# A change to a kernel

A Trainium2 kernel in Tile for eight cores. Each change is traced through the code before it is run; then its result is given, and at the end why.

## The inputs

From the reference program:

~~~python
D_MODEL = 1024
BATCH = 1
SEQ = 2048
DEPTH = 1
HEAD_DIM = 64
W_A = D_MODEL // 4
W_B = D_MODEL // 2
W_C = D_MODEL // 4
NH_A = W_A // HEAD_DIM
NH_B = W_B // HEAD_DIM
NG_C = 4
G_C = W_C // NG_C
N_HEADS_TOTAL = NH_A + NH_B + W_C // HEAD_DIM
MIX_WIDTH = W_A + W_B + W_C
IN_COLS = 2 * W_A + 3 * W_B + W_C
CHUNK = 128
SB_BLOCK = 128
POOL_WINDOWS = (2, 4, 8, 16)
D_FF = ((8 * D_MODEL // 3) + 127) // 128 * 128
CONV_WIDTH = 3
EPS = 1e-6
kernel_name = "hybrid_sgu_stickbreak_pool_convffn"
_drawn_inputs = setup_float32
def setup_float32(seed: int = 0) -> dict:
    key = jax.random.key(0)
    ks = jax.random.split(key, 16)
    f32 = jnp.float32
    def nrm(k, shape, scale):
        return jax.random.normal(k, shape, f32) * scale
    return {
        "x": nrm(ks[0], (BATCH, SEQ, D_MODEL), 1.0),
        "norm1_g": 1.0 + nrm(ks[1], (DEPTH, D_MODEL), 0.05),
        "w_in": nrm(ks[2], (DEPTH, D_MODEL, IN_COLS), D_MODEL ** -0.5),
        "sgu_norm_g": 1.0 + nrm(ks[3], (DEPTH, W_A), 0.05),
        "sgu_w": nrm(ks[4], (DEPTH, NH_A, CHUNK, CHUNK), 0.05),
        "sgu_b": 1.0 + nrm(ks[5], (DEPTH, NH_A, CHUNK), 0.05),
        "pool_w": nrm(ks[6], (DEPTH, NG_C, G_C, G_C), G_C ** -0.5),
        "pool_scale": 1.0 + nrm(ks[7], (DEPTH, W_C), 0.05),
        "mix_norm_g": 1.0 + nrm(ks[8], (DEPTH, MIX_WIDTH), 0.05),
        "w_o": nrm(ks[9], (DEPTH, MIX_WIDTH, D_MODEL), MIX_WIDTH ** -0.5),
        "norm2_g": 1.0 + nrm(ks[10], (DEPTH, D_MODEL), 0.05),
        "w_up": nrm(ks[11], (DEPTH, D_MODEL, 2 * D_FF), D_MODEL ** -0.5),
        "conv_w": nrm(ks[12], (DEPTH, CONV_WIDTH, 2 * D_FF), CONV_WIDTH ** -0.5),
        "conv_b": nrm(ks[13], (DEPTH, 2 * D_FF), 0.01),
        "w_down": nrm(ks[14], (DEPTH, D_FF, D_MODEL), D_FF ** -0.5),
        "final_g": 1.0 + nrm(ks[15], (D_MODEL,), 0.05),
    }
def setup_float32(seed=0):
    import zlib
    import numpy as np
    out = dict(_drawn_inputs(seed))
    spreads = {}
    factors = {'sgu_norm_g': 8.0, 'sgu_b': 7.794, 'pool_scale': 3.039, 'conv_b': 8.0}
    for name, (base, spread) in spreads.items():
        noise = np.random.default_rng([zlib.crc32(name.encode()), seed]).standard_normal(out[name].shape)
        drawn = base * np.exp(spread * noise) if base else spread * noise
        out[name] = __import__('jax').numpy.asarray(drawn.astype(out[name].dtype))
    for name, factor in factors.items():
        out[name] = (out[name] * factor).astype(out[name].dtype)
    return out
def setup_inputs():
    return {k: jnp.asarray(v).astype(jnp.bfloat16) for k, v in setup_float32(0).items()}
~~~

## The kernel

This version passes the check below.

~~~python
from concourse import mybir, bass
F32 = mybir.dt.float32
BF16 = mybir.dt.bfloat16
AF = mybir.ActivationFunctionType
ALU = mybir.AluOpType
AX = mybir.AxisListType
P = 128
GROUPS = [list(range(8))]
EPS = 1e-6
NF = 22
def input_shard_spec():
    return {}
def _after(tc, later, earlier, why):
    tc.add_manual_dep(
        later.ins,
        earlier.ins.name,
        mybir.DependencyInfo(mybir.DependencyClass.NoSync, mybir.DependencyReason.DATA),
        reason=why,
    )
def kernel(tc, ins, outs):
    nc = tc.nc
    mm = nc.tensor.matmul
    out = outs[0]
    x = ins["x"]
    pid_sp = nc.sync.partition_id()
    pid_v = nc.vector.partition_id()
    from contextlib import ExitStack
    with ExitStack() as es:
        const = es.enter_context(tc.sbuf_pool(name="const", bufs=1))
        wts = es.enter_context(tc.sbuf_pool(name="wts", bufs=1))
        act = es.enter_context(tc.sbuf_pool(name="act", bufs=1))
        small = es.enter_context(tc.sbuf_pool(name="small", bufs=1))
        work = es.enter_context(tc.sbuf_pool(name="work", bufs=2))
        pmm = es.enter_context(tc.psum_pool(name="pmm", bufs=2))
        attn_psum = ExitStack()
        psz = attn_psum.enter_context(tc.psum_pool(name="psz", bufs=2))
        pav = attn_psum.enter_context(tc.psum_pool(name="pav", bufs=2))
        reg = es.enter_context(tc.sbuf_pool(name="reg", bufs=1))
        es.enter_context(tc.manual_schedule(engines={mybir.EngineType.PE}))
        class Region:
            def __init__(self, at, end):
                self.at, self.end = at, end
            def tile(self, shape, dtype, name):
                n = 4 if dtype == F32 else 2
                for d in shape[1:]:
                    n *= d
                t = reg.tile(shape, dtype, name=name, offset=self.at)
                self.at += -(-n // 32) * 32
                assert self.at <= self.end, name
                return t
        SP_BYTES, ALL_BYTES, WO_BYTES = 34816, 34816 + 40960, 34816 + 40960 + 16384
        REG_BYTES = WO_BYTES + 16384
        win = Region(SP_BYTES, ALL_BYTES)
        early = Region(9216, SP_BYTES)
        def _sync(later, earlier):
            tc.add_manual_dep(
                later.ins,
                earlier.ins.name,
                mybir.DependencyInfo(mybir.DependencyClass.Sync, mybir.DependencyReason.DATA),
                reason="bulk loads keep out of the way of the exchanges",
            )
        front = ExitStack()
        front.enter_context(tc.manual_schedule(engines={mybir.EngineType.DVE, mybir.EngineType.Activation}))
        xb = [act.tile([P, 1024], BF16, name=f"x{b}") for b in range(2)]
        w_in = ins["w_in"]
        stage = Region(ALL_BYTES, WO_BYTES).tile([P, 8, 1024], BF16, name="stage")
        w_qk = win.tile([P, 8, 8, 128], BF16, name="w_qk")
        w_v = win.tile([P, 8, 512], BF16, name="w_v")
        w_a = win.tile([P, 8, 512], BF16, name="w_a")
        win.at = SP_BYTES + 34816
        w_p = win.tile([P, 8, 256], BF16, name="w_p")
        wi = w_in[0].rearrange("(k p) c -> p k c", p=P)
        send = [early.tile([P, 8, 192], BF16, name=f"send{b}") for b in range(2)]
        early.at = SP_BYTES - 5632
        hT_all = act.tile([P, 2, 8, P], BF16, name="hT", tag="hT")
        hT = [hT_all[:, b, :, :] for b in range(2)]
        rowsg = early.tile([P, P], BF16, name="rowsg")
        rows1 = early.tile([P, P], BF16, name="rows1")
        rows2 = early.tile([P, P], BF16, name="rows2")
        sguw = early.tile([P, 4, P], BF16, name="sguw")
        xh = early.tile([P, 1024], BF16, name="xh")
        hTh = act.tile([P, 8, P], BF16, name="hTh", tag="yT1")
        heat = Region(0, 9216).tile([P, 512], BF16, name="heat")
        nc.vector.memset(heat[:], 1.0)
        warm = pav.tile([P, 512], F32, name="warm", tag="av")
        def heating(n):
            for _ in range(n):
                mm(warm[:], heat[:, 0:128], heat[:], start=True, stop=True)
        heating(12)
        nc.vector.memset(rowsg[:], 0.0)
        nc.vector.memset(rows1[:], 0.0)
        nc.vector.memset(rows2[:], 0.0)
        nc.scalar.dma_start(out=rowsg[0:8, :], in_=ins["norm1_g"][0].rearrange("(k p) -> k p", p=P))
        def load_x(b):
            nc.sync.dma_start(out=xb[b][:], in_=x[0, bass.ds(pid_sp * 128 + 1024 * b, 128), :])
        load_x(0)
        for c in range(4):
            nc.sync.dma_start(out=stage[:, 2 * c:2 * c + 2, :], in_=wi[:, 2 * c:2 * c + 2, 512:1536])
            if c == 2:
                load_x(1)
        nc.gpsimd.memset(xh[:], 0.0)
        for c in range(2):
            nc.sync.dma_start(out=w_v[:, 4 * c:4 * c + 4, :], in_=wi[:, 4 * c:4 * c + 4, 1536:2048])
        for c in range(2):
            nc.sync.dma_start(out=w_a[:, 4 * c:4 * c + 4, :], in_=wi[:, 4 * c:4 * c + 4, 0:512])
        nc.sync.dma_start(out=xh[0:16, :], in_=x[0, bass.ds(((pid_sp + 15) & 15) * 128 + 112, 16), :])
        nc.sync.dma_start(out=xh[16:32, :], in_=x[0, bass.ds(pid_sp * 128 + 1008, 16), :])
        second = []
        def dma2(**kw):
            second.append(nc.sync.dma_start(**kw))
        cw = ins["conv_w"]
        dma2(out=rows1[8:16, :], in_=ins["norm2_g"][0].rearrange("(k p) -> k p", p=P))
        dma2(out=rows1[16:24, :], in_=ins["mix_norm_g"][0].rearrange("(k p) -> k p", p=P))
        dma2(out=rows1[24:28, :], in_=ins["sgu_b"][0])
        dma2(out=sguw[:], in_=ins["sgu_w"][0].rearrange("h t s -> t h s"))
        sgug = const.tile([P, 256], BF16, name="sgug")
        dma2(out=sgug[:], in_=ins["sgu_norm_g"][0].partition_broadcast(P))
        dma2(out=w_p[:], in_=wi[:, :, 2048:2304])
        pscale = const.tile([P, 256], BF16, name="pscale")
        dma2(out=pscale[:], in_=ins["pool_scale"][0].partition_broadcast(P))
        poolw = const.tile([P, 2, 64], BF16, name="poolw")
        for g in range(4):
            dma2(out=poolw[64 * (g % 2):64 * (g % 2) + 64, g // 2, :], in_=ins["pool_w"][0, g])
        dma2(out=rows1[28:72, :], in_=ins["conv_b"][0].rearrange("(k p) -> k p", p=P))
        dma2(out=rows1[72:116, :], in_=cw[0, 0].rearrange("(k p) -> k p", p=P))
        dma2(out=rows2[0:44, :], in_=cw[0, 1].rearrange("(k p) -> k p", p=P))
        dma2(out=rows2[44:88, :], in_=cw[0, 2].rearrange("(k p) -> k p", p=P))
        fing = const.tile([P, 1024], BF16, name="fing")
        dma2(out=fing[:], in_=ins["final_g"][:].partition_broadcast(P))
        wup_d = ins["w_up"][0].rearrange("(k p) c -> p k c", p=P)
        NG = 6
        w_up = []
        late = Region(SP_BYTES, ALL_BYTES)
        g2reg = Region(WO_BYTES, REG_BYTES)
        bulk = []
        def bulk_dma(out_, in_):
            d = nc.sync.dma_start(out=out_, in_=in_)
            if len(bulk) >= 2:
                _sync(d, bulk[-2])
            for g in gate:
                _sync(d, g)
            bulk.append(d)
        gate = []
        def hold(inst):
            gate[:] = [inst]
        def load_up(g):
            n = min(4, NF - 4 * g) * P
            pair = []
            for h in range(2):
                t = (wts if g < 2 else g2reg if g == 2 else late).tile([P, 8, n], BF16, name=f"wup{g}_{h}")
                for k in range(0, 8, 4):
                    bulk_dma(t[:, k:k + 4, :], wup_d[:, k:k + 4, 2816 * h + 512 * g:2816 * h + 512 * g + n])
                pair.append(t)
            w_up.append(pair)
        def select01(t, pattern, base, cm, op=ALU.is_ge, inv=0.0, src=1.0):
            nc.gpsimd.memset(t, src)
            nc.gpsimd.affine_select(out=t, in_=t, pattern=pattern, compare_op=op, fill=inv, base=base, channel_multiplier=cm)
        ident = const.tile([P, P], BF16, name="ident")
        select01(ident[:], [[1, P]], 0, -1, op=ALU.is_equal)
        shift = const.tile([P, P], BF16, name="shift")
        select01(shift[:], [[1, P]], -64, -1, op=ALU.is_equal)
        tri = const.tile([P, P], BF16, name="tri")
        select01(tri[:], [[-1, P]], 0, 1, src=-8.0)
        never = const.tile([P, P], BF16, name="never")
        select01(never[:], [[1, P]], 0, -1, op=ALU.is_gt, inv=-1e30, src=0.0)
        nhalf = const.tile([P, 8], F32, name="nhalf")
        nc.gpsimd.memset(nhalf[:], -0.5)
        idx8 = small.tile([P, 8], F32, name="idx8")
        nc.gpsimd.iota(idx8[:], pattern=[[1, 8]], base=0, channel_multiplier=0, allow_small_or_imprecise_dtypes=True)
        gv = const.tile([P, 8], F32, name="gv")
        tp = pmm.tile([P, P], BF16, name="tpv", tag="mm")
        nc.tensor.transpose(tp[:], rowsg[:], ident[:])
        nc.vector.tensor_copy(gv[:], tp[:, 0:8])
        g1 = gv[:]
        def rms_scale(src, name):
            scr = work.tile([P, 1024], BF16, name="scr", tag="scr", bufs=1)
            ss = small.tile([P, 1], F32, name=f"ss_{name}")
            nc.scalar.activation(scr[:], src, AF.Square, scale=1.0 / 32, accum_out=ss[:])
            ms = small.tile([P, 1], F32, name=f"ms_{name}")
            nc.vector.tensor_scalar(ms[:], ss[:], EPS, None, ALU.add)
            rs = small.tile([P, 1], F32, name=f"rs_{name}")
            nc.gpsimd.tensor_tensor(rs[:], ms[:], nhalf[:, 0:1], ALU.pow)
            return rs
        def transpose_scale(src, dst, g, n=P, parts=(0, 1)):
            for c in parts:
                tp = pmm.tile([P, 4, P], BF16, name="tp", tag="mm")
                for k in range(4):
                    nc.tensor.transpose(tp[:, k, :], src[:, 512 * c + P * k:512 * c + P * k + P], ident[:])
                last = nc.vector.tensor_tensor(dst[:, 4 * c:4 * c + 4, :], tp[:, :, 0:n], g[:, 4 * c:4 * c + 4].unsqueeze(2).to_broadcast([P, 4, n]), ALU.mult)
            return last
        nc.gpsimd.memset(hTh[:], 0.0)
        def scaled(src, name):
            rs = rms_scale(src[:], name)
            xn = work.tile([P, 1024], BF16, name="xn")
            nc.vector.tensor_scalar(xn[:], src[:], rs[:], None, ALU.mult)
            return xn
        recv_all = act.tile([P, 16, 192], BF16, name="recv_all", tag="recv_gT")
        recv = [recv_all[:, 8 * b:8 * b + 8, :] for b in range(2)]
        def arrange(copy, c, q):
            copy(w_qk[:, 2 * c:2 * c + 2, :, 64 * q:64 * q + 64], stage[:, 2 * c:2 * c + 2, 512 * q:512 * q + 512].rearrange("p k (h d) -> p k h d", d=64))
        def qk_part(b, k):
            if k == 0:
                qk_ps[b] = [pav.tile([P, 4, P], F32, name="psqk", tag="av") for _ in range(2)]
            for h in range(8):
                mm(qk_ps[b][h // 4][:, h % 4, :], w_qk[:, k, h, :], hT[b][:, k, :], start=(k == 0 and h % 4 == 0), stop=(k == 7), skip_group_check=True)
        def qk_out(b):
            nc.vector.tensor_copy(send[b][:, 0:4, 0:128], qk_ps[b][0][:])
            nc.scalar.copy(send[b][:, 4:8, 0:128], qk_ps[b][1][:])
        def v_part(b):
            v_mm(b, range(8))
            send_qkv(b)
        def v_mm(b, ks):
            if ks[0] == 0:
                v_ps[b] = pmm.tile([P, 512], F32, name="pv", tag="mm")
            for k in ks:
                mm(v_ps[b][:], hT[b][:, k, :], w_v[:, k, :], start=(k == 0), stop=(k == 7))
        def send_qkv(b):
            pv = v_ps[b]
            sent = nc.vector.tensor_copy(send[b][:, :, 128:192], pv[:].rearrange("p (h d) -> p h d", d=64))
            if b == 0:
                for d in second:
                    _sync(d, sent)
            with tc.collective(replica_groups=GROUPS, shared_outs=[recv[b]], sems=1, stream=f"qkv{b}") as cc:
                inc = cc.remote_dma_broadcast_einops(recv[b], send[b][:], remote_sem=cc.sems[0], rearrange="R P S F -> S P R F")
                cc.wait_inc(cc.sems[0], inc, acquire=[recv[b]])
        qk_ps, v_ps = [None, None], [None, None]
        xn0 = scaled(xb[0], "x0")
        heating(2)
        arrange(nc.scalar.copy, 0, 1)
        arrange(nc.vector.tensor_copy, 0, 0)
        normed = transpose_scale(xn0, hT[0], g1)
        arrange(nc.scalar.copy, 1, 1)
        arrange(nc.vector.tensor_copy, 1, 0)
        heating(4)
        for k in range(4):
            qk_part(0, k)
        arrange(nc.scalar.copy, 2, 1)
        arrange(nc.vector.tensor_copy, 2, 0)
        for k in range(4, 6):
            qk_part(0, k)
        xn1 = scaled(xb[1], "x1")
        arrange(nc.vector.tensor_copy, 3, 0)
        arrange(nc.vector.tensor_copy, 3, 1)
        transpose_scale(xn1, hT[1], g1)
        for k in range(6, 8):
            qk_part(0, k)
        qk_out(0)
        breg = Region(WO_BYTES, REG_BYTES)
        ph = breg.tile([P, 256], BF16, name="ph")
        def halo_square():
            halo_rs.append(rms_scale(xh[:], "xh"))
        def halo_scale():
            xn = work.tile([P, 1024], BF16, name="xn")
            nc.vector.tensor_scalar(xn[:], xh[:], halo_rs[0][:], hmask[:], ALU.mult, ALU.mult)
            halo_rs.append(xn)
        def halo_t(c):
            transpose_scale(halo_rs[1], hTh[:, :, 0:32], g1, 32, (c,))
        halo_rs = []
        def halo_pool():
            php = pmm.tile([P, 256], F32, name="php", tag="mm")
            for k in range(8):
                mm(php[:], hTh[:, k, :], w_p[:, k, :], start=(k == 0), stop=(k == 7))
            nc.vector.tensor_copy(ph[:], php[:])
        gelus = []
        btiles = [
            {
                n: breg.tile(shape, dt, name=f"{n}{b}")
                for n, shape, dt in (
                    ("uv", [P, 512], F32), ("sqv", [P, 4, 64], F32), ("vg", [P, 256], BF16),
                    ("yac", [P, 8, 64], F32), ("pb", [P, 256], BF16), ("dT", [P, 2, P], BF16), ("yn", [P, 512], BF16),
                )
            }
            for b in range(2)
        ]
        rates = {}
        def head_rate(src, name):
            sq = work.tile([P, 8, 64], F32, name="sq", tag="scr", bufs=1)
            nc.scalar.activation(sq[:], src, AF.Square, scale=0.125)
            ss = small.tile([P, 8], F32, name=f"hs_{name}")
            nc.vector.tensor_reduce(ss[:], sq[:], AX.X, ALU.add)
            nc.vector.tensor_scalar(ss[:], ss[:], EPS, None, ALU.add)
            rates[name] = small.tile([P, 8], F32, name=f"hr_{name}")
            nc.gpsimd.tensor_tensor(rates[name][:], ss[:], nhalf[:], ALU.pow)
        def head_scale(src, dst, name):
            nc.vector.tensor_tensor(dst, src, rates[name][:].unsqueeze(2).to_broadcast([P, 8, 64]), ALU.mult)
        pas = [None, None]
        def gate_in(b, half):
            if half == 0:
                pas[b] = pav.tile([P, 512], F32, name="pa", tag="av")
            for k in range(4 * half, 4 * half + 4):
                mm(pas[b][:], hT[b][:, k, :], w_a[:, k, :], start=(k == 0), stop=(k == 7))
            if half == 1:
                nc.vector.tensor_copy(btiles[b]["uv"][:], pas[b][:])
        def gelu(b):
            uv = btiles[b]["uv"]
            gelus.append(nc.scalar.activation(uv[:], uv[:], AF.Gelu))
        def pool_in(b):
            pp = pmm.tile([P, 256], F32, name="pp", tag="mm")
            for k in range(8):
                mm(pp[:], hT[b][:, k, :], w_p[:, k, :], start=(k == 0), stop=(k == 7))
            nc.vector.tensor_copy(btiles[b]["pb"][:], pp[:])
        sgu_rs = []
        def sgu_square(b):
            uv, sq = btiles[b]["uv"], btiles[b]["sqv"]
            v4 = uv[:, 256:512].rearrange("p (h d) -> p h d", d=64)
            nc.vector.tensor_tensor(sq[:], v4, v4, ALU.mult)
            ss = small.tile([P, 4], F32, name=f"sgs{b}")
            nc.vector.tensor_reduce(ss[:], sq[:], AX.X, ALU.add)
            nc.vector.tensor_scalar(ss[:], ss[:], 1.0 / 64, EPS, ALU.mult, ALU.add)
            rs = small.tile([P, 4], F32, name=f"sgr{b}")
            nc.gpsimd.tensor_tensor(rs[:], ss[:], nhalf[:, 0:4], ALU.pow)
            sgu_rs.append(rs)
        def sgu_scale(b):
            uv, sq, vg = btiles[b]["uv"], btiles[b]["sqv"], btiles[b]["vg"]
            v4 = uv[:, 256:512].rearrange("p (h d) -> p h d", d=64)
            nc.vector.tensor_tensor(sq[:], v4, sgu_rs[b][:].unsqueeze(2).to_broadcast([P, 4, 64]), ALU.mult)
            nc.vector.tensor_tensor(vg[:], sq[:].rearrange("p h d -> p (h d)"), sgug[:], ALU.mult)
        def sgu_mix(b):
            bt = btiles[b]
            uv, vg, yac = bt["uv"], bt["vg"], bt["yac"]
            pss = pmm.tile([P, 4, 64], F32, name="pss", tag="mm")
            for h in range(4):
                mm(pss[:, h, :], wmT[:, h, :], vg[:, 64 * h:64 * h + 64], start=(h == 0), stop=True, skip_group_check=True)
            nc.vector.tensor_tensor(yac[:, 0:4, :], pss[:], sgub.unsqueeze(2).to_broadcast([P, 4, 64]), ALU.add)
            nc.vector.tensor_tensor(yac[:, 0:4, :], yac[:, 0:4, :], uv[:, 0:256].rearrange("p (h d) -> p h d", d=64), ALU.mult)
        def gate_rate(b):
            head_rate(btiles[b]["yac"][:], f"ac{b}")
        def gate_scale(b):
            head_scale(btiles[b]["yac"][:], btiles[b]["yn"][:].rearrange("p (h d) -> p h d", d=64), f"ac{b}")
        def sgu_out(b):
            yn = btiles[b]["yn"]
            tp = pmm.tile([P, 4, P], BF16, name="tpy", tag="mm")
            for k in range(4):
                nc.tensor.transpose(tp[:, k, :], yn[:, P * k:P * k + P], ident[:])
            for a in range(2):
                gsl = gm[:, 6 * a:6 * a + 2].unsqueeze(2).to_broadcast([P, 2, P])
                nc.vector.tensor_tensor(yT[b][:, 6 * a:6 * a + 2, :], tp[:, 2 * a:2 * a + 2, :], gsl, ALU.mult)
        def pool_mix(b):
            bt = btiles[b]
            pb, dT = bt["pb"], bt["dT"]
            for q in range(2):
                pd = pmm.tile([P, 2, P], F32, name="pd", tag="mm")
                mm(pd[:], pb[:, P * q:P * q + P], band[b][:, 2 * q:2 * q + 2, :], start=True, stop=False)
                mm(pd[:, :, 0:16], ph[:, P * q:P * q + P], hband[b][:, 2 * q:2 * q + 2, :], start=False, stop=True)
                nc.vector.tensor_copy(dT[0:64, q, :], pd[0:64, 0, :])
                nc.vector.tensor_copy(dT[64:128, q, :], pd[64:128, 1, :])
        def pool_out(b):
            dT, yac = btiles[b]["dT"], btiles[b]["yac"]
            pc = pmm.tile([P, 2, P], F32, name="pc", tag="mm")
            for q in range(2):
                mm(pc[:, q, :], dT[:, q, :], pw[:, q, :], start=(q == 0), stop=True, skip_group_check=True)
            nc.vector.tensor_copy(yac[:, 4:8, :], pc[:].rearrange("p q (h d) -> p (q h) d", d=64))
        spp = [Region(0, 9216), Region(9216, SP_BYTES)]
        q2 = [None, None]
        sp = {}
        barrier = []
        yb_recv = [act.tile([P, 8, 64], BF16, name=f"ybr{b}") for b in range(2)]
        def phase(insts_prev, inst):
            for p_ in insts_prev:
                _after(tc, inst, p_, "activation table order")
        shifted = []
        areg = Region(SP_BYTES, ALL_BYTES)
        acc = {}
        def attn_prep(b):
            t = act.tile([P, 1024], BF16, name=f"q2_{b}", tag=f"qx{b}")
            for c in range(2):
                ps = psz.tile([P, 512], F32, name="psq", tag="z") if b == 0 else pmm.tile([P, 512], F32, name="psq", tag="mm")
                shifted.append(mm(ps[:], shift[:], recv[b][:, 4 * c:4 * c + 4, 0:128], start=True, stop=True))
                copy = nc.vector.tensor_copy if c == 0 else nc.scalar.copy
                copy(t[:, 512 * c:512 * c + 512], ps[:])
            for i in range(8 * b + 7, 8 * b - 1, -1):
                lo = 128 * i - 1024 * b
                a = areg.tile([P, 1024 - lo], BF16, name=f"acc{i}")
                nc.sync.dma_start(out=a[64:128, :], in_=t[64:128, lo:1024])
                nc.gpsimd.memset(a[0:64, 0:128], 0.0)
                acc[b, i] = a[:]
            if b == 1:
                a = areg.tile([P, 8, 1024], BF16, name="accs")
                nc.sync.dma_start(out=a[64:128, :, :], in_=t[64:128, :].unsqueeze(1).to_broadcast([64, 8, 1024]))
                for i in range(8):
                    acc[b, i] = a[:, i, :]
            q2[b] = t
        def kmat(i):
            return recv[i // 8][:, i % 8, 0:128]
        def chunks(lo):
            return [(max(lo, 512 * c), 512 * c + 512) for c in range(2) if 512 * c + 512 > lo]
        def attn_soft(b, i):
            lo = max(0, 128 * i - 1024 * b)
            ps = psz.tile([P, 1024], F32, name="z1", tag="z")
            for a, e in chunks(lo):
                mm(ps[:, a:e], kmat(i), q2[b][:, a:e], start=True, stop=True, skip_group_check=True)
            if i >= 8 * b:
                mm(ps[:, lo:lo + 128], ident[:], never[:], start=False, stop=True, skip_group_check=True)
            t = spp[b].tile([P, 1024 - lo], BF16, name=f"sp{b}_{i}")
            last = nc.scalar.activation(t[:], ps[:, lo:1024], AF.Softplus, scale=0.125)
            sp[b, i] = t
            if i > 0:
                sums.append((b, i, t, 1024 - lo))
            phase(barrier, last)
            softs.append(last)
        def add_sums(b, i, t, w):
            fold = work.tile([64, 1024], BF16, name="fold", bufs=2)
            nxt = acc[b, i - 1][0:64, -w:]
            copy = nc.vector.tensor_copy if b == 1 and i < 5 else nc.gpsimd.tensor_copy
            copy(fold[:, 0:w], t[64:128, :])
            if i == 8 * b + 7:
                nc.vector.tensor_tensor(nxt, fold[:, 0:w], t[0:64, :], ALU.add)
            else:
                nc.vector.tensor_tensor(fold[:, 0:w], fold[:, 0:w], t[0:64, :], ALU.add)
                nc.vector.tensor_tensor(nxt, acc[b, i][0:64, :], fold[:, 0:w], ALU.add)
        softs, exps = [], []
        def scores(b, i):
            lo = max(0, 128 * i - 1024 * b)
            s = sp[b, i]
            ps = psz.tile([P, 1024], F32, name="z2", tag="z")
            for a, e in chunks(lo):
                mm(ps[:, a:e], kmat(i), acc[b, i][:, a - lo:e - lo], start=True, stop=False, skip_group_check=True)
            if i >= 8 * b:
                mm(ps[:, lo:lo + 128], ident[:], never[:], start=False, stop=False, skip_group_check=True)
            for a, e in chunks(lo):
                mm(ps[:, a:e], tri[:], s[:, a - lo:e - lo], start=False, stop=True, skip_group_check=True)
            att = work.tile([P, 1024], BF16, name="att", bufs=3)
            ex = nc.scalar.activation(att[:, lo:1024], ps[:, lo:1024], AF.Exp, scale=0.125)
            phase(barrier, ex)
            exps.append(ex)
            return att
        av = [None, None]
        def values(b, i, att):
            if i == 8 * b + 7:
                av[b] = pav.tile([P, 8, 64], F32, name="av", tag="av")
            lo = max(0, 128 * i - 1024 * b)
            for j in range(7, lo // 128 - 1, -1):
                mm(av[b][:, j, :], att[:, 128 * j:128 * j + 128], recv[i // 8][:, i % 8, 128:192], start=(i == 8 * b + 7 and j == 7), stop=(i == 0), skip_group_check=True)
        def send_y(b):
            ysend = work.tile([P, 8, 64], BF16, name="ybs", tag="th")
            head_scale(av[b][:], ysend[:], f"b{b}")
            with tc.collective(replica_groups=GROUPS, shared_outs=[yb_recv[b]], sems=1, stream=f"y{b}") as cc:
                inc = cc.remote_dma_broadcast_einops(yb_recv[b], ysend[:], remote_sem=cc.sems[0], rearrange="R P S F -> S P R F")
                cc.wait_inc(cc.sems[0], inc, acquire=[yb_recv[b]])
        x2 = [None, None]
        halo = [act.tile([P, 9, 16], BF16, name=f"halo{b}") for b in range(2)]
        nc.gpsimd.memset(halo[0][:, 0, :], 0.0)
        def mix_t(b):
            tp = pmm.tile([P, 4, P], BF16, name="tpb", tag="mm")
            yb = yb_recv[b].rearrange("p h d -> p (h d)")
            for k in range(4):
                arrived = nc.tensor.transpose(tp[:, k, :], yb[:, P * k:P * k + P], ident[:])
            nc.vector.tensor_tensor(yT[b][:, 2:6, :], tp[:], gm[:, 2:6].unsqueeze(2).to_broadcast([P, 4, P]), ALU.mult)
            x2[b] = act.tile([P, 1024], F32, name=f"x2_{b}", tag=f"qx{b}")
            hold(arrived)
        def mix_o(b, c):
            po = pmm.tile([P, 512], F32, name="po", tag="mm")
            order = (0, 1, 6, 7, 2, 3, 4, 5)
            for n, k in enumerate(order):
                mm(po[:], yT[b][:, k, :], w_o[:, k, 512 * c:512 * c + 512], start=(n == 0), stop=(n == 7))
            nc.vector.tensor_tensor(x2[b][:, 512 * c:512 * c + 512], po[:], xb[b][:, 512 * c:512 * c + 512], ALU.add)
        mixed = [None, None]
        def mix_rate(b):
            rates[f"m{b}"] = rms_scale(x2[b][:], f"m{b}")
        def mix_scale(b):
            mixed[b] = work.tile([P, 1024], BF16, name="xn")
            nc.vector.tensor_scalar(mixed[b][:], x2[b][:], rates[f"m{b}"][:], None, ALU.mult)
        def mix_norm(b):
            transpose_scale(mixed[b], h2T[b][:, :, 2:130], g2)
            hs = small.tile([P, 8, 2], BF16, name=f"hs{b}")
            nc.vector.tensor_copy(hs[:], h2T[b][:, :, 128:130])
            if b == 1:
                nc.vector.tensor_copy(halo[1][:, 0, :], halo[0][:, 8, :])
            dst = halo[b][:, 1:9, :]
            with tc.collective(replica_groups=GROUPS, shared_outs=[dst], sems=1, stream=f"halo{b}") as cc:
                inc = cc.remote_dma_broadcast_einops(dst, hs[:].rearrange("p k c -> p (k c)"), remote_sem=cc.sems[0], repeat="R p f -> S p R f")
                cc.wait_inc(cc.sems[0], inc, acquire=[dst])
        def halo_in(b):
            nc.vector.tensor_copy(h2T[b][:, :, 0:2], halo[b][:, bass.ds(pid_v, 1), :].rearrange("p o (k c) -> p (o k) c", c=2))
        gT = [None]
        ffn_last = [None]
        silus = []
        pending, taps = [], []
        def last_tap():
            while taps:
                dst, src, w, t1 = taps.pop(0)
                nc.vector.scalar_tensor_tensor(dst, src, w, t1, ALU.mult, ALU.add)
        def finish():
            while pending:
                j0, hs, nh, zc = pending.pop(0)
                th = work.tile([P, 2, 2, P], BF16, name="th", tag="th")
                phase(exps, nc.scalar.activation(th[:, :, 0:nh], zc[0][:, :, 0:nh], AF.Silu))
                nc.vector.tensor_tensor(gT[0][:, j0:j0 + 2, hs], th[:, :, 0:nh], zc[1][:, :, 0:nh], ALU.mult)
        def ffn(u, halves):
            if gT[0] is None:
                gT[0] = act.tile([P, NF, 2, P], BF16, name="gT", tag="recv_gT")
            hs = slice(halves[0], halves[-1] + 1)
            nh = len(halves)
            g, j0 = u // 2, 2 * u
            zc = [work.tile([P, 2, 2, P], BF16, name=f"zc{h}") for h in range(2)]
            for j in (j0, j0 + 1):
                jj = j - 4 * g
                for h in range(2):
                    pu = pff.tile([P, 2, 130], F32, name="pu", tag="pu")
                    for k in range(8):
                        ffn_last[0] = mm(pu[:, 0:nh, :], w_up[g][h][:, k, P * jj:P * jj + P], h2T_all[:, hs, k, :], start=(k == 0), stop=(k == 7), skip_group_check=True)
                    w0, w1, w2, bb = conv_scalars(h, j)
                    t1 = work.tile([P, 2, P], F32, name="t1", bufs=3)[:, 0:nh]
                    nc.scalar.activation(t1, pu[:, 0:nh, 2:130], AF.Identity, scale=w2, bias=bb)
                    nc.vector.scalar_tensor_tensor(t1, pu[:, 0:nh, 1:129], w1, t1, ALU.mult, ALU.add)
                    last_tap()
                    taps.append((zc[h][:, j - j0, 0:nh], pu[:, 0:nh, 0:128], w0, t1))
                if j == j0:
                    finish()
            pending.append((j0, hs, nh, zc))
        ereg = Region(SP_BYTES, ALL_BYTES)
        def down(b):
            every = ereg.tile([P, 8, 1024], BF16, name=f"every{b}")
            x3 = x2[b]
            for c in range(2):
                pd = pmm.tile([P, 512], F32, name="pdn", tag="mm")
                for j in range(NF):
                    mm(pd[:], gT[0][:, j, b, :], w_dn[min(j // 7, 2)][:, j - 7 * min(j // 7, 2), 512 * c:512 * c + 512], start=(j == 0), stop=(j == NF - 1))
                nc.vector.tensor_tensor(x3[:, 512 * c:512 * c + 512], pd[:], x2[b][:, 512 * c:512 * c + 512], ALU.add)
            rs = rms_scale(x3[:], f"f{b}")
            o = work.tile([P, 1024], BF16, name="o", tag="scr", bufs=1)
            nc.vector.scalar_tensor_tensor(o[:], x3[:], rs[:], fing[:], ALU.mult, ALU.mult)
            with tc.collective(replica_groups=GROUPS, shared_outs=[every[:]], sems=1, stream=f"out{b}") as cc:
                inc = cc.remote_dma_broadcast_einops(every[:], o[:], remote_sem=cc.sems[0], repeat="R p f -> S p R f")
                cc.wait_inc(cc.sems[0], inc, acquire=[every[:]])
            nc.sync.dma_start(out=out[0, 1024 * b:1024 * b + 1024, :].rearrange("(r p) f -> p r f", p=P), in_=every[:])
        pos = const.tile([P, 4, 16], F32, name="pos")
        setup = nc.gpsimd.iota(pos[:], pattern=[[0, 4], [1, 16]], base=1, channel_multiplier=0, allow_small_or_imprecise_dtypes=True)
        _after(tc, setup, normed, "activations first")
        pidf = const.tile([P, 1], F32, name="pidf")
        nc.vector.tensor_copy(pidf[:], idx8[:, bass.ds(pid_v, 1)])
        pid128 = small.tile([P, 1], F32, name="pid128")
        _after(tc, nc.vector.tensor_scalar(pid128[:], pidf[:], 128.0, None, ALU.mult), normed, "activations first")
        hmask = const.tile([P, 1], F32, name="hmask")
        hm = small.tile([P, 1], F32, name="hm")
        _after(tc, nc.gpsimd.memset(hm[:], 1.0), normed, "activations first")
        nc.gpsimd.affine_select(out=hm[:], in_=hm[:], pattern=[[0, 1]], compare_op=ALU.is_ge, fill=0.0, base=-16, channel_multiplier=1)
        nc.vector.tensor_tensor(hmask[:], hm[:], pidf[:], ALU.max)
        nc.vector.tensor_scalar(hmask[:], hmask[:], 1.0, None, ALU.min)
        band = [win.tile([P, 4, P], BF16, name=f"band{b}") for b in range(2)]
        hband = [breg.tile([P, 4, 16], BF16, name=f"hband{b}") for b in range(2)]
        b01 = early.tile([P, 4, P], BF16, name="b01")
        h01 = [early.tile([P, 4, 16], BF16, name=f"h01_{b}") for b in range(2)]
        invc = early.tile([P, 4, 16], F32, name="invc")
        tmpb = early.tile([P, 4, 16], F32, name="tmpb")
        WINDOWS = (2, 4, 8, 16)
        _after(tc, nc.gpsimd.memset(b01[:], 1.0), normed, "activations first")
        nc.gpsimd.affine_select(out=b01[:], in_=b01[:], pattern=[[0, 4], [1, P]], compare_op=ALU.is_ge, fill=0.0, base=0, channel_multiplier=-1)
        for b in range(2):
            select01(h01[b][:], [[0, 4], [0, 16]], 15 + 16 * b, -1)
        for g, w in enumerate(WINDOWS):
            nc.gpsimd.affine_select(out=b01[:, g, :], in_=b01[:, g, :], pattern=[[-1, P]], compare_op=ALU.is_ge, fill=0.0, base=w - 1, channel_multiplier=1)
            for b in range(2):
                nc.gpsimd.affine_select(out=h01[b][:, g, :], in_=h01[b][:, g, :], pattern=[[-1, 16]], compare_op=ALU.is_ge, fill=0.0, base=w - 17 - 16 * b, channel_multiplier=1)
            nc.vector.tensor_scalar(invc[:, g, :], pos[:, g, :], pid128[:], float(w), ALU.add, ALU.min)
        nc.vector.reciprocal(invc[:], invc[:])
        nc.vector.tensor_tensor(tmpb[:], b01[:, :, 0:16], invc[:], ALU.mult)
        def bands():
            for g, w in enumerate(WINDOWS):
                nc.vector.scalar_tensor_tensor(band[1][:, g, :], b01[:, g, :], 1.0 / w, ident[:], ALU.mult, ALU.subtract)
                nc.vector.tensor_scalar(hband[1][:, g, :], h01[1][:, g, :], 1.0 / w, None, ALU.mult)
            nc.vector.tensor_copy(band[0][:], band[1][:])
            nc.vector.tensor_tensor(band[0][:, :, 0:16], tmpb[:], ident[:, 0:16].unsqueeze(1).to_broadcast([P, 4, 16]), ALU.subtract)
            nc.vector.tensor_tensor(hband[0][:], h01[0][:], invc[:], ALU.mult)
        pw = const.tile([P, 2, P], BF16, name="pw")
        nc.gpsimd.memset(pw[:], 0.0)
        def pool_weights():
            for g in range(4):
                a, q = 64 * (g % 2), g // 2
                nc.vector.tensor_tensor(pw[a:a + 64, q, a:a + 64], poolw[a:a + 64, q, :], pscale[a:a + 64, 64 * g:64 * g + 64], ALU.mult)
        v_part(0)
        halo_square()
        table = small.tile([P, 1], F32, name="table")
        nc.scalar.activation(table[:], nhalf[:, 0:1], AF.Softplus)
        bands()
        halo_scale()
        for k in range(8):
            qk_part(1, k)
        attn_prep(0)
        qk_out(1)
        gate_in(0, 0)
        sums = []
        def settle(n):
            while len(sums) > n:
                add_sums(*sums.pop(0))
        ahead = {
            6: [lambda: v_mm(1, range(0, 4))],
            5: [lambda: v_mm(1, range(4, 8)), lambda: send_qkv(1)],
            2: [pool_weights],
            1: [lambda: attn_prep(1)],
        }
        for i in range(7, -1, -1):
            attn_soft(0, i)
            for fn in ahead.get(i, ()):
                fn()
            settle(2)
        gate_in(0, 1)
        vec = const.tile([P, 256], F32, name="vec")
        wmT = const.tile([P, 4, P], BF16, name="wmT")
        def vectors():
            for i, r in enumerate((rows1, rows2)):
                tp = pmm.tile([P, P], BF16, name="tpv", tag="mm")
                nc.tensor.transpose(tp[:], r[:], ident[:])
                nc.vector.tensor_copy(vec[:, P * i:P * i + P], tp[:])
        def gates():
            tp = pmm.tile([P, 4, P], BF16, name="tpw", tag="mm")
            for h in range(4):
                nc.tensor.transpose(tp[:, h, :], sguw[:, h, :], ident[:])
            nc.vector.tensor_copy(wmT[:], tp[:])
            nc.gpsimd.affine_select(out=wmT[:], in_=wmT[:], pattern=[[0, 4], [1, P]], compare_op=ALU.is_ge, fill=0.0, base=0, channel_multiplier=-1)
        fill = {
            12: [lambda: floor(0)],
            11: [vectors],
            10: [gates],
            8: [lambda: floor(1)],
            6: [lambda: gate_in(1, 0)],
            3: [lambda: gate_in(1, 1)],
        }
        def floor(b):
            k = recv[b][0:64, :, 0:128]
            nc.vector.tensor_scalar(k, k, 0.0, -8.0, ALU.mult, ALU.add)
        for i in range(15, -1, -1):
            attn_soft(1, i)
            for fn in fill.get(i, ()):
                fn()
            settle(4)
        gelu(0)
        gelu(1)
        phase(softs, gelus[0])
        phase(softs, gelus[1])
        _after(tc, nc.scalar.activation(table[:], nhalf[:, 0:1], AF.Exp), gelus[1], "activation table order")
        pool_in(0)
        pool_in(1)
        halo_t(0)
        halo_t(1)
        g2, gm = vec[:, 8:16], vec[:, 16:24]
        sgub = vec[:, 24:28]
        def conv_scalars(h, j):
            f = 22 * h + j
            return vec[:, 72 + f:73 + f], vec[:, 128 + f:129 + f], vec[:, 172 + f:173 + f], vec[:, 28 + f:29 + f]
        barrier = list(gelus)
        hold(shifted[2])
        for g in range(2):
            load_up(g)
        w_o = Region(ALL_BYTES, WO_BYTES).tile([P, 8, 1024], BF16, name="w_o")
        for k in range(0, 8, 2):
            bulk_dma(w_o[:, k:k + 2, :], ins["w_o"][0].rearrange("(k p) c -> p k c", p=P)[:, k:k + 2, :])
        fill = {
            (0, 7): [halo_pool],
            (0, 6): [lambda: pool_mix(0)],
            (0, 5): [lambda: settle(3)],
            (0, 4): [lambda: pool_mix(1)],
            (0, 3): [lambda: sgu_square(0), lambda: settle(2)],
            (0, 2): [lambda: pool_out(0)],
            (0, 1): [lambda: sgu_scale(0)],
            (0, 0): [lambda: pool_out(1)],
            (1, 15): [lambda: head_rate(av[0][:], "b0")],
            (1, 14): [lambda: settle(1), lambda: sgu_mix(0)],
            (1, 12): [lambda: send_y(0), lambda: gate_rate(0)],
            (1, 11): [lambda: settle(0), lambda: sgu_square(1)],
            (1, 10): [lambda: gate_scale(0)],
            (1, 9): [lambda: sgu_out(0)],
            (1, 8): [lambda: sgu_scale(1)],
            (1, 7): [lambda: mix_t(0)],
            (1, 6): [lambda: mix_o(0, 0)],
            (1, 5): [lambda: mix_o(0, 1)],
            (1, 4): [lambda: mix_rate(0)],
            (1, 3): [lambda: mix_scale(0), lambda: sgu_mix(1)],
            (1, 2): [lambda: mix_norm(0)],
            (1, 1): [lambda: gate_rate(1)],
            (1, 0): [lambda: gate_scale(1), lambda: halo_in(0)],
        }
        yT = [act.tile([P, 8, P], BF16, name=f"yT{b}", tag=f"yT{b}") for b in range(2)]
        h2T_all = act.tile([P, 2, 8, 130], BF16, name="h2T", tag="hT")
        h2T = [h2T_all[:, b, :, :] for b in range(2)]
        behind = None
        for b in range(2):
            for i in range(8 * b + 7, -1, -1):
                att = scores(b, i)
                if behind:
                    values(*behind)
                for fn in fill.get((b, i), ()):
                    fn()
                behind = (b, i, att)
        values(*behind)
        held = Region(0, 9216).tile([P, 8, 64], F32, name="held")
        nc.vector.tensor_copy(held[:], av[1][:])
        av[1] = held
        head_rate(av[1][:], "b1")
        load_up(2)
        attn_psum.close()
        pff = es.enter_context(tc.psum_pool(name="pff", bufs=6, reuse_waits="tile"))
        ffn(0, (0,))
        send_y(1)
        ffn(1, (0,))
        sgu_out(1)
        ffn(2, (0,))
        mix_t(1)
        ffn(3, (0,))
        mix_o(1, 0)
        mix_o(1, 1)
        load_up(3)
        mix_rate(1)
        ffn(4, (0,))
        mix_scale(1)
        ffn(5, (0,))
        mix_norm(1)
        for u in (6, 7):
            ffn(u, (0,))
        halo_in(1)
        ffn(0, (1,))
        hold(ffn_last[0])
        for g in range(4, NG):
            load_up(g)
        wdn_d = ins["w_down"][0].rearrange("(k p) c -> p k c", p=P)
        dreg = Region(0, SP_BYTES)
        w_dn = []
        for c in (0, 7):
            w_dn.append(dreg.tile([P, 7, 1024], BF16, name=f"wdn{c}"))
            for k in (0, 2, 4):
                n = 3 if k == 4 else 2
                bulk_dma(w_dn[-1][:, k:k + n, :], wdn_d[:, c + k:c + k + n, :])
        w_dn.append(Region(ALL_BYTES, WO_BYTES).tile([P, 8, 1024], BF16, name="wdn14"))
        for k in range(0, 8, 2):
            bulk_dma(w_dn[-1][:, k:k + 2, :], wdn_d[:, 14 + k:16 + k, :])
        for u in range(1, 8):
            ffn(u, (1,))
        for u in range(8, 11):
            ffn(u, (0, 1))
        last_tap()
        finish()
        down(0)
        down(1)
        front.close()
~~~

## The check

Each version is built for the chip and then run in the instruction-level simulator with its race detector on. The run must end, and the outputs must be finite and agree with the reference within bounds. A version can fail by a data race, a semaphore race, a deadlock, NaN or inf, wrong values, a read of memory that it has not written, or a refusal by the build. The simulator fills memory that was never written with NaN and refuses most reads of bytes that still belong to an earlier tile. Tile gives a tile its slot at its first write; tiles of one tag take their slots in the order in which the code first writes them, while other ready work may be reordered; a deadlock over slots is found when the kernel is built. The race detector takes semaphore waits and drains, with what follows from them, as order. Queue order serves between TensorE's matmuls and transposes, except in the row-tile case below; on another engine it does not order a compute instruction's write after an earlier compute instruction's read, whatever the distance. It also counts as data races, when nothing orders them, two engines on one PSUM bank and 32-partition quadrant, reads included; two matmuls from different row tiles of one tiling mode into one bank and quadrant; and two Pool instructions in which different Q7 cores both read or both write the same 16 partitions, the cores being counted from each operand's start partition. A wait on an engine's compute instruction covers its earlier compute instructions. Most reads of SBUF or PSUM bytes last written under another tensor's name are refused, padding included.

## Change 1, to the kernel above

~~~diff
--- before.py
+++ after.py
@@ -401,8 +401,7 @@
         def add_sums(b, i, t, w):
             fold = work.tile([64, 1024], BF16, name="fold", bufs=2)
             nxt = acc[b, i - 1][0:64, -w:]
-            copy = nc.vector.tensor_copy if b == 1 and i < 5 else nc.gpsimd.tensor_copy
-            copy(fold[:, 0:w], t[64:128, :])
+            nc.gpsimd.tensor_copy(fold[:, 0:w], t[64:128, :])
             if i == 8 * b + 7:
                 nc.vector.tensor_tensor(nxt, fold[:, 0:w], t[0:64, :], ALU.add)
             else:
@@ -450,7 +449,7 @@
             hold(arrived)
         def mix_o(b, c):
             po = pmm.tile([P, 512], F32, name="po", tag="mm")
-            order = (0, 1, 6, 7, 2, 3, 4, 5)
+            order = (2, 3, 4, 5, 0, 1, 6, 7) if b == 0 else (0, 1, 6, 7, 2, 3, 4, 5)
             for n, k in enumerate(order):
                 mm(po[:], yT[b][:, k, :], w_o[:, k, 512 * c:512 * c + 512], start=(n == 0), stop=(n == 7))
             nc.vector.tensor_tensor(x2[b][:, 512 * c:512 * c + 512], po[:], xb[b][:, 512 * c:512 * c + 512], ALU.add)
@@ -528,15 +527,11 @@
         setup = nc.gpsimd.iota(pos[:], pattern=[[0, 4], [1, 16]], base=1, channel_multiplier=0, allow_small_or_imprecise_dtypes=True)
         _after(tc, setup, normed, "activations first")
         pidf = const.tile([P, 1], F32, name="pidf")
-        nc.vector.tensor_copy(pidf[:], idx8[:, bass.ds(pid_v, 1)])
         pid128 = small.tile([P, 1], F32, name="pid128")
-        _after(tc, nc.vector.tensor_scalar(pid128[:], pidf[:], 128.0, None, ALU.mult), normed, "activations first")
         hmask = const.tile([P, 1], F32, name="hmask")
         hm = small.tile([P, 1], F32, name="hm")
         _after(tc, nc.gpsimd.memset(hm[:], 1.0), normed, "activations first")
         nc.gpsimd.affine_select(out=hm[:], in_=hm[:], pattern=[[0, 1]], compare_op=ALU.is_ge, fill=0.0, base=-16, channel_multiplier=1)
-        nc.vector.tensor_tensor(hmask[:], hm[:], pidf[:], ALU.max)
-        nc.vector.tensor_scalar(hmask[:], hmask[:], 1.0, None, ALU.min)
         band = [win.tile([P, 4, P], BF16, name=f"band{b}") for b in range(2)]
         hband = [breg.tile([P, 4, 16], BF16, name=f"hband{b}") for b in range(2)]
         b01 = early.tile([P, 4, P], BF16, name="b01")
@@ -552,10 +547,15 @@
             nc.gpsimd.affine_select(out=b01[:, g, :], in_=b01[:, g, :], pattern=[[-1, P]], compare_op=ALU.is_ge, fill=0.0, base=w - 1, channel_multiplier=1)
             for b in range(2):
                 nc.gpsimd.affine_select(out=h01[b][:, g, :], in_=h01[b][:, g, :], pattern=[[-1, 16]], compare_op=ALU.is_ge, fill=0.0, base=w - 17 - 16 * b, channel_multiplier=1)
-            nc.vector.tensor_scalar(invc[:, g, :], pos[:, g, :], pid128[:], float(w), ALU.add, ALU.min)
-        nc.vector.reciprocal(invc[:], invc[:])
-        nc.vector.tensor_tensor(tmpb[:], b01[:, :, 0:16], invc[:], ALU.mult)
         def bands():
+            nc.vector.tensor_copy(pidf[:], idx8[:, bass.ds(pid_v, 1)])
+            nc.vector.tensor_scalar(pid128[:], pidf[:], 128.0, None, ALU.mult)
+            nc.vector.tensor_tensor(hmask[:], hm[:], pidf[:], ALU.max)
+            nc.vector.tensor_scalar(hmask[:], hmask[:], 1.0, None, ALU.min)
+            for g, w in enumerate(WINDOWS):
+                nc.vector.tensor_scalar(invc[:, g, :], pos[:, g, :], pid128[:], float(w), ALU.add, ALU.min)
+            nc.vector.reciprocal(invc[:], invc[:])
+            nc.vector.tensor_tensor(tmpb[:], b01[:, :, 0:16], invc[:], ALU.mult)
             for g, w in enumerate(WINDOWS):
                 nc.vector.scalar_tensor_tensor(band[1][:, g, :], b01[:, g, :], 1.0 / w, ident[:], ALU.mult, ALU.subtract)
                 nc.vector.tensor_scalar(hband[1][:, g, :], h01[1][:, g, :], 1.0 / w, None, ALU.mult)
@@ -574,11 +574,12 @@
         nc.scalar.activation(table[:], nhalf[:, 0:1], AF.Softplus)
         bands()
         halo_scale()
-        for k in range(8):
+        for k in range(6):
             qk_part(1, k)
         attn_prep(0)
+        for k in range(6, 8):
+            qk_part(1, k)
         qk_out(1)
-        gate_in(0, 0)
         sums = []
         def settle(n):
             while len(sums) > n:
@@ -586,6 +587,7 @@
         ahead = {
             6: [lambda: v_mm(1, range(0, 4))],
             5: [lambda: v_mm(1, range(4, 8)), lambda: send_qkv(1)],
+            3: [lambda: gate_in(0, 0)],
             2: [pool_weights],
             1: [lambda: attn_prep(1)],
         }
@@ -623,7 +625,7 @@
             attn_soft(1, i)
             for fn in fill.get(i, ()):
                 fn()
-            settle(4)
+            settle(5)
         gelu(0)
         gelu(1)
         phase(softs, gelus[0])
@@ -647,28 +649,27 @@
             bulk_dma(w_o[:, k:k + 2, :], ins["w_o"][0].rearrange("(k p) c -> p k c", p=P)[:, k:k + 2, :])
         fill = {
             (0, 7): [halo_pool],
-            (0, 6): [lambda: pool_mix(0)],
-            (0, 5): [lambda: settle(3)],
-            (0, 4): [lambda: pool_mix(1)],
-            (0, 3): [lambda: sgu_square(0), lambda: settle(2)],
+            (0, 6): [lambda: pool_mix(0), lambda: settle(4)],
+            (0, 4): [lambda: pool_mix(1), lambda: settle(3)],
+            (0, 3): [lambda: sgu_square(0)],
             (0, 2): [lambda: pool_out(0)],
-            (0, 1): [lambda: sgu_scale(0)],
+            (0, 1): [lambda: sgu_scale(0), lambda: settle(2)],
             (0, 0): [lambda: pool_out(1)],
             (1, 15): [lambda: head_rate(av[0][:], "b0")],
-            (1, 14): [lambda: settle(1), lambda: sgu_mix(0)],
-            (1, 12): [lambda: send_y(0), lambda: gate_rate(0)],
-            (1, 11): [lambda: settle(0), lambda: sgu_square(1)],
-            (1, 10): [lambda: gate_scale(0)],
-            (1, 9): [lambda: sgu_out(0)],
-            (1, 8): [lambda: sgu_scale(1)],
-            (1, 7): [lambda: mix_t(0)],
+            (1, 14): [lambda: sgu_mix(0)],
+            (1, 12): [lambda: send_y(0)],
+            (1, 11): [lambda: gate_rate(0)],
+            (1, 10): [lambda: settle(1)],
+            (1, 9): [lambda: gate_scale(0)],
+            (1, 8): [lambda: mix_t(0)],
+            (1, 7): [lambda: sgu_out(0)],
             (1, 6): [lambda: mix_o(0, 0)],
             (1, 5): [lambda: mix_o(0, 1)],
-            (1, 4): [lambda: mix_rate(0)],
-            (1, 3): [lambda: mix_scale(0), lambda: sgu_mix(1)],
-            (1, 2): [lambda: mix_norm(0)],
-            (1, 1): [lambda: gate_rate(1)],
-            (1, 0): [lambda: gate_scale(1), lambda: halo_in(0)],
+            (1, 4): [lambda: mix_rate(0), lambda: settle(0)],
+            (1, 3): [lambda: mix_scale(0)],
+            (1, 2): [lambda: mix_norm(0), lambda: sgu_square(1)],
+            (1, 1): [lambda: sgu_scale(1)],
+            (1, 0): [lambda: halo_in(0)],
         }
         yT = [act.tile([P, 8, P], BF16, name=f"yT{b}", tag=f"yT{b}") for b in range(2)]
         h2T_all = act.tile([P, 2, 8, 130], BF16, name="h2T", tag="hT")
@@ -692,9 +693,12 @@
         pff = es.enter_context(tc.psum_pool(name="pff", bufs=6, reuse_waits="tile"))
         ffn(0, (0,))
         send_y(1)
+        sgu_mix(1)
+        gate_rate(1)
         ffn(1, (0,))
+        gate_scale(1)
+        ffn(2, (0,))
         sgu_out(1)
-        ffn(2, (0,))
         mix_t(1)
         ffn(3, (0,))
         mix_o(1, 0)
@@ -705,9 +709,9 @@
         mix_scale(1)
         ffn(5, (0,))
         mix_norm(1)
-        for u in (6, 7):
-            ffn(u, (0,))
+        ffn(6, (0,))
         halo_in(1)
+        ffn(7, (0,))
         ffn(0, (1,))
         hold(ffn_last[0])
         for g in range(4, NG):
~~~

### Trace

1. The hunks, in the diff's order.
- `add_sums`: the `fold` copy is always on Pool.
- `mix_o`: k order for b=0 becomes 2,3,4,5,0,1,6,7.
- Setup: the DVE writes of `pidf`, `pid128`, `hmask`, `invc`, `tmpb` move into `bands()`; two `_after` edges go.
- `attn_prep(0)` moves between k=5 and k=6 of `qk_part(1, k)`; `gate_in(0, 0)` moves to i=3 of the first soft loop.
- `settle(4)` becomes `settle(5)`, and the score-loop fill table is rearranged.
- The tail: `sgu_mix(1)`, `gate_rate(1)`, `gate_scale(1)` move among the `ffn` calls, `sgu_out(1)` goes behind `ffn(2)`, and `halo_in(1)` ahead of `ffn(7)`.

2. Pool `fold` copy. Operands are SBUF BF16, `t[64:128, :]` into `fold[:, 0:w]`, with no PSUM, so the engine is legal (the Trainium skill's PSUM page bars Pool only from PSUM). DVE then reads `fold`, a cross-engine dependency that Tile covers with a semaphore. `fold` has two slots, and a third copy waits for the DVE reads of the first. Could different Q7 cores touch the same bytes? Every `fold` write starts at partition 0 and every read of `t` at 64, so one core holds each share every time. No other Pool instruction touches these tiles.

3. Sums by hand. The first loop ends with (0,2) and (0,1) queued. In the second, i=15, 14, 13 give lengths 3, 4, 5; i=12 gives 6 and pops (0,2); i=11 pops (0,1); i=10 pops (1,15); i=3 pops (1,8); i=0 appends nothing and pops nothing. The last pop is at i=1: after its append the queue holds 6 and (1,6) goes. Left are (1,5), (1,4), (1,3), (1,2), (1,1).
The fills: (0,6) `settle(4)` does (1,5) and writes acc 4; (0,4) writes acc 3; (0,1) writes acc 2; (1,10) writes acc 1; (1,4) writes acc 0. Readers: `scores(1,4)` needs acc 4, long done; `scores(1,1)` needs acc 1, done at (1,10); `scores(1,0)` needs acc 0, done at (1,4). Every accumulator is written before its reader.

4. Does (1,8) meet an unavailable `accs`? `accs` starts at offset 18432 of the region and ends at 34816, overlapping `w_v` (16384 to 24576) and `w_a` (24576 to 32768). `w_a` is last read by `gate_in(1, 1)` at i=3. (1,8), the first sum that writes into `accs`, now pops at i=3 after that fill, so PE has its matmuls issued before DVE needs the tile. No cycle there.

5. `attn_prep(0)` before k=6. The b=0 accumulators take 256+512+...+2048 = 9216 bytes from SP_BYTES, over `w_qk` (16384 bytes), still read by `qk_part(1, 6)` and `qk_part(1, 7)`. Could this overwrite weights or lock up? A slot is granted at the first write, once the earlier tile's accessors are done, so the DMAs and Pool memsets into `acc{i}` wait for k=7. PE is manual: psq c=0, psq c=1, k=6, k=7. The psq matmuls need `recv[0]`, `shift` and two `z` slots; k=6 and 7 need `hT[1]`, `w_qk` and the open `qk_ps[1]`. The DVE and ACT copies write `q2_0`, not `acc`. Nothing PE, DVE or ACT must do before k=7 needs `acc`; its first compute use there is `add_sums(0, 7)` at i=5. The wait is one-way.

6. PSUM. `pav` first writes stay in order: warm, psqk four times, pa, pa, av, av. `pa` for b=0 begins at i=3, after `qk_out(1)` has emptied both slots. The psq groups use `psz`, different banks from the `qk_ps[1]` groups they interrupt, so no `start` clears another's bits.

7. `bands()`. Does any reader precede a moved write? `pidf` precedes `pid128` and `hmask`; `invc` is filled for four g before `reciprocal`; `tmpb` precedes `band[0]`; `halo_scale()`, which reads `hmask`, follows `bands()`. Sources `idx8`, `pos`, `hm`, `b01`, `h01` come from Pool, whose work waits at most on `normed`, earlier in DVE order. `invc` and `tmpb` end at 34816 in `early`; the sp tiles of b=1 that overlap them (i=0, offset 32768) are written much later. The dropped `_after` edges were order hints; manual DVE order puts these writes behind `normed` anyway.

8. Gate path, b=0. `pool_out(0)` at (0,2), `sgu_mix(0)` at (1,14), `gate_rate(0)` at (1,11), `gate_scale(0)` at (1,9), `sgu_out(0)` at (1,7). `mix_t(0)` at (1,8) fills yT 2:6 and sets `x2[0]`; `sgu_out(0)` fills 0:2 and 6:8; `mix_o(0, 0)` at (1,6) reads all eight. The new order sums the same eight k, with `start` on n=0 and `stop` on n=7. `send_y(0)` at (1,12) precedes the wait for arrival on every core.

9. Gate path, b=1. Square at (1,2), scale at (1,1), then mix, rate, scale, `sgu_out(1)` in order; `sgu_rs` is appended 0 then 1. The danger is `load_up(2)`, written earlier, whose tiles cover WO_BYTES to REG_BYTES. The layout is `ph` 512, b=0 7680, b=1 7680, hbands 256, so `wup2_1` from offset 8192 covers all of b=1. Its DMA waits for `sgu_out(1)`, the last reader of `yn1`. That runs after `ffn(2)`; the first user of group 2 is `ffn(4)`, behind it. `ffn(0)` to `ffn(3)` use groups 0 and 1 only. The wait is satisfiable and data is not overwritten.

10. Tags in the tail. `scr` has one slot: head_rate b1, gate_rate(1), mix_rate(1) take turns with finished readers. `pss` uses `pmm`, still open beside six `pff` banks, eight in all. `held` carries `av[1]` for `send_y(1)` unchanged.

11. `halo_in(1)` writes `h2T[1]` columns 0:2 after `mix_norm(1)`; `ffn(7, (0,))` reads half 0 only, and `ffn(0, (1,))` follows. Other cores send their halo before waiting, so DVE waiting here closes no loop.

12. Weighing. The riskiest new access is the write of `acc{i}` over `w_qk` while k=6 and 7 remain; it is closed by the slot wait together with the PE order in which k=7 depends on nothing in `acc`. The second is `wup2_1` over `yn1`, closed by `sgu_out(1)` preceding `ffn(4)`. No fault was found; the forecast is a pass.

Verdict before the run: it passes the check (chance of passing: 87 in 100).

### Result

The version deadlocked.

~~~text
concourse.bass_interp.DeadlockException: Deadlock detected!
Tile wup2_1_1370 (needed by I-1371, InstDMACopy from kernel.py::137) is waiting for a slot of tag 'offset=100352 bytes=8192 bufs=1 align_bytes=32' of pool 'reg' (bufs=1); live tiles on the bytes of that tag's free slots: yac1_356.
Tile t1_1551 (needed by I-1552, InstActivation from kernel.py::503) is waiting for a slot of tag 't1' (without tag= or offset=, a tile's tag is its name) of pool 'work' (bufs=3); all of that tag's slots are held by t1_1506, t1_1522, t1_1535.
If the tiles on a line above must be live at the same time, raise bufs= for their tag or give some of them another tag.
If tiles on the same bytes must be live at the same time, give one of them other bytes, for example with offset= or a larger ring window.
Core 0, ins I-1510, InstTensorTensor from kernel.py::285 deadlocked waiting for instruction I-1371, InstDMACopy from kernel.py::137 to start in instruction I-1510
Core 0, ins I-1524, InstTensorScalarPtr from kernel.py::504 deadlocked waiting for instruction I-1510, InstTensorTensor from kernel.py::285 to start in instruction I-1524
Core 0, ins I-1525, InstTensorScalarPtr from kernel.py::481 deadlocked waiting for instruction I-1524, InstTensorScalarPtr from kernel.py::504 to start in instruction I-1525
Core 0, ins I-1537, InstTensorScalarPtr from kernel.py::504 deadlocked waiting for instruction I-1525, InstTensorScalarPtr from kernel.py::481 to start in instruction I-1537
Core 0, ins I-1538, InstTensorScalarPtr from kernel.py::481 deadlocked waiting for instruction I-1524, InstTensorScalarPtr from kernel.py::504 to complete in instruction I-1538
Core 0, ins I-1541, InstTensorTensor from kernel.py::487 deadlocked waiting for instruction I-1525, InstTensorScalarPtr from kernel.py::481 to complete in instruction I-1541
Core 0, ins I-1541, InstTensorTensor from kernel.py::487 deadlocked waiting for instruction I-1538, InstTensorScalarPtr from kernel.py::481 to start in instruction I-1541
[cut]
~~~

## Trying a fix

The message has `wup2_1` waiting for live `yac1`, and I-1510, a `tensor_tensor` at line 285 (`head_scale`), waiting for I-1371, the bulk DMA into `wup2_1`. Tiles placed on overlapping bytes keep their first writes in program order. In `reg`, `wup2_1` covers offsets 8192 to 16384 past WO_BYTES, `yac1` 11776 to 13824 and `yn1` 14848 to 15872. The change moved `gate_scale(1)`, which first writes `yn1` and last reads `yac1`, behind `load_up(2)`. So `yn1` must follow `wup2_1`, while `wup2_1` waits for that same read of `yac1`: a cycle. The `t1` line and the DVE waits follow from I-1510; the rest is cut. A repair must put `load_up(2)` behind the first write of `yn1` and before `ffn(4, (0,))`. Moving the load keeps the new gate order.

~~~diff
--- before.py
+++ after.py
@@ -689,5 +689,4 @@
         av[1] = held
         head_rate(av[1][:], "b1")
-        load_up(2)
         attn_psum.close()
         pff = es.enter_context(tc.psum_pool(name="pff", bufs=6, reuse_waits="tile"))
@@ -698,4 +697,5 @@
         ffn(1, (0,))
         gate_scale(1)
+        load_up(2)
         ffn(2, (0,))
         sgu_out(1)
~~~

`yn1` is now first written before `wup2_1`, whose DMA waits only for its last read by the transposes of `sgu_out(1)`. Those need nothing from group 2, and `ffn(4, (0,))` comes later. `load_up(3)` still follows, so `w_up` keeps its order, and `mix_t(1)` has not yet changed the gate. No space is added. Other late tiles of b=1, `sqv1` and `vg1`, are first written inside the score loop. The remaining risk is a second fault hidden by this one. Chance of passing: 88 in 100.

The patched version passed the check.

The run confirms that the cycle is gone and that no second fault stood behind it in the check; the patched version was not run on a chip. The patch cures the fault and keeps the change's gate order. It gives up writing group 2's loads ahead of `ffn(0, (0,))` in the code; behind `sgu_out(1)` is another place. "A repair must put" is too strong: the message also names the way of giving one of the tiles, here `yn1`, other bytes. "waits only for its last read" is too narrow: `bulk_dma` also adds `bulk[-2]` and the gate.

## Why change 1 failed

Of tiles placed on overlapping bytes, the one written first in the code goes first, and each later one waits for the last use of those before it. The check's text gives the slot at the first write; that the order also binds tiles of different tags on shared bytes is shown by the message. The earlier kernel was protected by calling `gate_scale(1)` at `(1, 0)`, ahead of `load_up(2)`.

On a chip. The build stops while the instructions are being ordered, so no program exists and nothing reaches a chip.

The trace in hindsight. Step 9 went wrong. It had the right bytes, but said: "Its DMA waits for `sgu_out(1)`, the last reader of `yn1`." That assumed `yn1` already held its bytes when `load_up(2)` was reached, with the last reader checked and the first write not. Asking in which order the overlapping tiles are first written would have shown the cycle.

The closing of step 9, "The wait is satisfiable", and step 12's "closed by `sgu_out(1)` preceding `ffn(4)`" fall with it. That order matters only once `yn1` has its slot, as it does in the patched version.

Step 1 also miscounts, without bearing on the result: the diff drops one `_after` edge, the one on `pid128`, not two, and step 7 repeats the plural.

The sums of step 3, the offsets of step 4 and the layout of step 9 recount correctly.

To carry over. When a change moves a tile's first write past the first write of another tile on the same bytes, check which is written first in the code, and whether any use of an older tile that the earlier one must wait for is the later first write itself, depends on it, or stands behind it in its engine's order.
